# A change to a kernel

A Trainium2 kernel in Tile for eight cores. Each change is traced through the code before it is run; then its result is given, and at the end why.

## The inputs

From the reference program:

~~~python
D_MODEL = 1024
BATCH = 1
SEQ = 1024
DEPTH = 1
D_MIX = D_MODEL
D_SSM = D_MIX // 2
SSM_GROUP = 16
N_SSM_GROUPS = D_SSM // SSM_GROUP
SSM_STATE = 64
N_DIR = 2
DT_MIN = 1e-3
DT_MAX = 1e-1
N_HEADS = 8
QK_NOPE_DIM = 64
QK_ROPE_DIM = 32
V_HEAD_DIM = 64
D_ATTN = N_HEADS * V_HEAD_DIM
Q_LORA_RANK = 256
KV_LORA_RANK = 128
ROPE_THETA = 10000.0
Q_BLOCK = 128
D_IN = D_SSM + Q_LORA_RANK + KV_LORA_RANK + QK_ROPE_DIM
N_EXPERTS = 64
TOP_K = 6
N_EXPERT_GROUPS = 8
TOPK_GROUPS = 4
D_EXPERT = 256
N_SHARED = 1
ROUTED_SCALE = 2.5
EXPERT_BLOCK = 128
DEEPNORM_ALPHA = (2 * DEPTH) ** 0.25
DEEPNORM_BETA = (8 * DEPTH) ** -0.25
LN_EPS = 1e-5
RMS_EPS = 1e-6
kernel_name = "hybrid_s5_mla_moe_deepnorm_encoder"
~~~

The reference program's inputs, by name, type and shape, before any split over the cores:

~~~text
x: bfloat16 [1, 1024, 1024]
w_in: bfloat16 [1, 1024, 928]
lam_re: bfloat16 [1, 2, 32, 64]
lam_im: bfloat16 [1, 2, 32, 64]
log_dt: bfloat16 [1, 2, 32]
b_re: bfloat16 [1, 2, 32, 64, 16]
b_im: bfloat16 [1, 2, 32, 64, 16]
c_re: bfloat16 [1, 2, 32, 16, 64]
c_im: bfloat16 [1, 2, 32, 16, 64]
d_skip: bfloat16 [1, 512]
w_glu: bfloat16 [1, 512, 512]
b_glu: bfloat16 [1, 512]
q_norm_g: bfloat16 [1, 256]
w_uq: bfloat16 [1, 256, 768]
kv_norm_g: bfloat16 [1, 128]
w_ukv: bfloat16 [1, 128, 1024]
w_o: bfloat16 [1, 1024, 1024]
ln1_g: bfloat16 [1, 1024]
ln1_b: bfloat16 [1, 1024]
w_router: bfloat16 [1, 1024, 64]
router_bias: bfloat16 [1, 64]
we_gate: bfloat16 [1, 64, 1024, 256]
we_up: bfloat16 [1, 64, 1024, 256]
we_down: bfloat16 [1, 64, 256, 1024]
ws_gate: bfloat16 [1, 1024, 256]
ws_up: bfloat16 [1, 1024, 256]
ws_down: bfloat16 [1, 256, 1024]
ln2_g: bfloat16 [1, 1024]
ln2_b: bfloat16 [1, 1024]
~~~

## The kernel

This version passes the check below. Parts that the changes do not touch are left out, as marked.

~~~python
import math
import numpy as np
import ml_dtypes
from concourse import bass, mybir
from concourse.libnrt import PhysicalAddress, get_dma_mask_from_physical, logical_to_physical_core_id
F32 = mybir.dt.float32
BF = mybir.dt.bfloat16
FH = mybir.dt.float16
I32 = mybir.dt.int32
ALU = mybir.AluOpType
AF = mybir.ActivationFunctionType
AX = mybir.AxisListType
GROUPS = [list(range(8))]
# ... lines 14 to 17 left out
NS = 128
# ... lines 19 to 45 left out
    slot = (1024.0 + np.arange(128))[:, None]
# ... lines 47 to 53 left out
def kernel(tc, ins, outs):
# ... lines 55 to 58 left out
    with tc.sbuf_pool(name="w", bufs=1) as wp, \
            tc.tile_pool(name="dram", bufs=1, space=bass.MemoryType.DRAM) as dp, \
# ... lines 61 to 63 left out
def _body(tc, ins, outs, dram, wp, dp, pp):
    nc = tc.nc
    V, G, A, T, SP = nc.vector, nc.gpsimd, nc.scalar, nc.tensor, nc.sync
# ... lines 67 to 69 left out
    def psA(name):
        return pp.tile([128, 2, 512], F32, name=name, tag="A", bufs=2)
    def psB(shape, dt, name):
        return pp.tile(shape, dt, name=name, tag="B", bufs=4)
    def wt(shape, dt, name):
        return wp.tile(shape, dt, name=name)
    def k2(shape, dt, name):
        return wp.tile(shape, dt, name=name, tag="k2", bufs=20)
    def k1(shape, dt, name):
        return wp.tile(shape, dt, name=name, tag="k1", bufs=8)
    def k4(shape, dt, name):
        return wp.tile(shape, dt, name=name, tag="k4", bufs=19)
    def b16(shape, dt, name):
        return wp.tile(shape, dt, name=name, tag="b16", bufs=2)
    def push(cc, sem, src_of, dst_of, dsts=range(8), wide=False):
        for arm in tc.SwitchCoreId([mybir.EngineType.Pool], n=NARMS):
            me = arm.logical % 8
            pieces = {}
            for r in dsts:
# ... lines 89 to 93 left out
                pieces.setdefault(mask, []).append((
                    [bass.Src(src_of(me, r))], [bass.Dst(dst_of(me, r), rid=pa.rid, pnc=pa.pnc, write_sem=sem.sem)]))
            moves = [bass.RemoteDMATransfer(dma_engine_mask=m, pieces=p) for m, p in pieces.items()]
            cc.remote_dma_fused(moves)
# ... lines 98 to 101 left out
    def kpn(nm, *ix):
        a = ins[nm][0]
# ... lines 104 to 109 left out
    SP.dma_start(out=xo[:].unsqueeze(1), in_=xv[:, bass.ds(pid, 1), :])
    X = b16([128, 8, 1024], BF, "X")
# ... lines 112 to 117 left out
    w_uq = k4([128, 2, 768], BF, "w_uq")
# ... lines 119 to 125 left out
    csall = k1([128, 8, 32], F32, "csall")
# ... lines 127 to 129 left out
    A.dma_start(out=fc[:], in_=f_d[:])
    A.dma_start(out=prm[0:4].rearrange("g (d n) -> g d n", d=2), in_=ins["lam_re"][0].rearrange("d g n -> g d n"))
    A.dma_start(out=prm[4:8].rearrange("g (d n) -> g d n", d=2), in_=ins["lam_im"][0].rearrange("d g n -> g d n"))
    A.dma_start(out=prm[8:12].rearrange("g (d n) -> g d n", d=2),
                in_=ins["log_dt"][0].rearrange("d g -> g d").unsqueeze(2).to_broadcast([4, 2, 64]),
# ... lines 135 to 139 left out
    A.dma_start(out=prm[12:16].rearrange("g (j p) -> g j p", j=8),
                in_=ins["d_skip"][0].rearrange("(g p) -> g p", g=4).unsqueeze(1).to_broadcast([4, 8, 16]))
    zt = wp.tile([128, 1024], BF, name="zt", tag="yr")
    G.dma_start(out=gq[:], in_=ins["q_norm_g"][0].rearrange("(kb kp) -> kp kb", kp=128), allow_slow_non_contiguous=True)
    for k, nm in enumerate(("c_re", "c_im")):
        G.dma_start(out=cri[:, k], in_=ins[nm][0].rearrange("d g p n -> (g p) d n"))
    G.dma_start(out=gkv[:], in_=ins["kv_norm_g"][0].rearrange("(l o) -> l o", o=1), allow_slow_non_contiguous=True)
    for k, nm in enumerate(("b_re", "b_im")):
        for d in range(2):
            A.dma_start(out=bri[64 * d:64 * d + 64, k], in_=ins[nm][0, d].rearrange("g n p -> n g p"))
# ... lines 150 to 152 left out
    w_glu = k4([128, 4, 512], BF, "w_glu")
# ... lines 154 to 158 left out
    vec = {}
    for nm in ("ln1_g", "ln1_b"):
        vec[nm] = wt([128, 1024], BF, nm)
        SP.dma_start(out=vec[nm][:], in_=ins[nm][0].partition_broadcast(128))
    rbias = wt([128, 64], BF, "rbias")
    SP.dma_start(out=rbias[:], in_=ins["router_bias"][0].partition_broadcast(128))
    w_r = k1([128, 8, 64], BF, "w_r")
    SP.dma_start(out=w_r[:], in_=kpn("w_router"))
    part = dp.tile([1152, 1024], BF, name="part")
# ... lines 168 to 171 left out
    for b in range(9):
        SP.dma_start(out=part[128 * b:128 * b + 128, :], in_=zt[:])
    ws_d = k4([128, 2, 1024], BF, "ws_d")
    SP.dma_start(out=ws_d[:], in_=kpn("ws_down"))
    we_g, we_u, we_d = [], [], []
    def load_expert(e, big=False):
        t3 = b16([128, 4, 2048], BF, f"we{e}") if big else None
        for i, (lst, nm, kb, n) in enumerate(((we_g, "we_gate", 8, 256), (we_u, "we_up", 8, 256), (we_d, "we_down", 2, 1024))):
            if big:
                t = t3[:, i, :].rearrange("p (k n) -> p k n", k=kb)
            else:
                t = k4([128, kb, n], BF, f"{nm}{e}")[:]
            SP.dma_start(out=t, in_=kpn(nm, e))
            lst.append(t)
    for e in range(3):
        load_expert(e)
    idF, ex, slot1024 = fc[:, 0:128], fc[:, 128:265], fc[:, 265:266]
    idB, lm1, iota_b, idAh, idAl, onesB = (bc[:, 128 * i:128 * i + 128] for i in range(6))
    idH, rowid = hc[:, 0:128], hc[:, 128:192]
# ... lines 191 to 196 stand in the diff
    G.memset(mhalf[:], -0.5)
    mone = wt([128, 4], F32, "mone")
    G.memset(mone[:], -1.0)
    Zb = k4([128, 2, 4, 15, 16], BF, "Zb")
    V.memset(Zb[:], 0.0)
    Hp = wt([128, 2, 4, 129], BF, "Hp")
# ... lines 203 to 208 left out
    ukn = k1([128, 512], BF, "ukn")
    uq = w_uq[:].rearrange("p k (h e) -> p k h e", h=8)
    wn = []
    def warm(n, src=bc):
        wn.append(n)
        pw_ = pp.tile([128, 2, 512], F32, name=f"warm{len(wn)}", tag="A", bufs=2)
        for i in range(n):
            T.matmul(pw_[:, i % 2, :], src[:, 0:128], src[:, 0:512], start=True, stop=True)
    warm(9, zt)
# ... lines 218 to 220 left out
    Kn = k4([128, 8, 128], F32, "Kn")
# ... lines 222 to 228 left out
    kr = k1([128, 8, 32], F32, "kr")
    junk = k1([128, 256], F32, "junk")
    t1 = wt([128, 8, 16], F32, "rt1")
    t2 = wt([128, 8, 16], F32, "rt2")
    st = {}
    def turn_x(j):
        src = xo[:] if j is None else X[:, j, :]
        pt = pp.tile([128, 8, 128], BF, name=f"ptx{j}", tag="A", bufs=2)
        for k in range(8):
            T.transpose(pt[:, k, :], src[:, 128 * k:128 * k + 128], idB)
# ... lines 239 to 242 left out
        if j in (1, 3, 6):
            A.copy(XTs[j][:], pt[:])
        else:
            V.tensor_copy(out=XTs[j][:], in_=pt[:])
    def proj(j):
        pk = psB([128, 224], F32, f"pk{j}")
        for k in range(8):
            T.matmul(pk[:], XTs[j][:, k, :], wk[:, k], start=k == 0, stop=k == 7)
        V.tensor_copy(out=KV[:, j, :], in_=pk[:])
    def kpost(j):
        A.activation(junk[:, 0:128], KV[:, j, 0:128], AF.Square, accum_out=rr[:, j:j + 1])
    def kpost_u(q):
        A.copy(U[:, :, q:q + 4, :], KV[:, q:q + 4, 160:224].rearrange("c j (g p) -> c g j p", g=4))
    t3, t4 = t1[:, 0:4], t2[:, 0:4]
    def rope(V, dst, srcs, cc, ss, u1, u2):
        a, b = srcs[:, :, 0:16], srcs[:, :, 16:32]
        V.tensor_tensor(out=u1, in0=a, in1=cc, op=ALU.mult)
        V.tensor_tensor(out=u2, in0=b, in1=ss, op=ALU.mult)
        V.tensor_tensor(out=dst[:, :, 0:16], in0=u1, in1=u2, op=ALU.subtract)
        V.tensor_tensor(out=u1, in0=a, in1=ss, op=ALU.mult)
        V.tensor_tensor(out=u2, in0=b, in1=cc, op=ALU.mult)
        V.tensor_tensor(out=dst[:, :, 16:32], in0=u1, in1=u2, op=ALU.add)
    def kstats(q, n=4):
        V.tensor_scalar(out=rr[:, q:q + n], in0=rr[:, q:q + n], scalar1=1.0 / 128, scalar2=RMS_EPS,
                        op0=ALU.mult, op1=ALU.add)
        G.tensor_tensor(out=rr[:, q:q + n], in0=rr[:, q:q + n], in1=mhalf[:, 0:n], op=ALU.pow)
    def krope(q, E):
        s = slice(q, q + 4)
# ... lines 271 to 273 left out
        E.tensor_tensor(out=k3[:, s, 32:64], in0=kr[:, s], in1=k3[:, s, 0:32], op=ALU.subtract)
    def kropeT(q):
        pt = psB([96, 4, 128], BF, f"ptk3{q}")
        for i in range(4):
            T.transpose(pt[:, i, :], k3[:, q + i, :], idB)
        A.copy(KRT[:, 128 * q:128 * q + 512], pt[:].rearrange("r j c -> r (j c)"))
    def knorm(q):
        V.tensor_tensor(out=Kn[:, q:q + 4, :], in0=KV[:, q:q + 4, 0:128],
                        in1=rr[:, q:q + 4].unsqueeze(2).to_broadcast([128, 4, 128]), op=ALU.mult)
    def kturn(q):
        pt = psB([128, 4, 128], F32, f"ptk{q}")
        for i in range(4):
            T.transpose(pt[:, i, :], Kn[:, q + i, :], idF)
        kh = KTh[:, 128 * q:128 * q + 512]
        A.copy(kh, pt[:].rearrange("l i c -> l (i c)"))
        V.tensor_tensor(out=KTl[:, 128 * q:128 * q + 512], in0=pt[:].rearrange("l i c -> l (i c)"), in1=kh,
                        op=ALU.subtract)
    def kv16(q):
        A.copy(V16[:, q:q + 4, :], Kn[:, q:q + 4, :])
# ... lines 293 to 306 left out
        pt = psB([128, 16], BF, "ptprm")
        T.transpose(pt[:], prm[:], idB[0:16, 0:16])
        V.tensor_copy(out=P[:], in_=pt[:])
        A.activation(dt, P[:, 8:12], AF.Exp)
        G.tensor_scalar(out=lr, in0=P[:, 0:4], scalar1=-1e-4, scalar2=None, op0=ALU.min)
        G.tensor_tensor(out=rho, in0=lr, in1=dt, op=ALU.mult)
        G.tensor_tensor(out=Em[:], in0=ex[:, 0:9].unsqueeze(1).to_broadcast([128, 4, 9]),
                        in1=rho.unsqueeze(2).to_broadcast([128, 4, 9]), op=ALU.mult)
        A.activation(Em[:], Em[:], AF.Exp)
        G.tensor_tensor(out=tq, in0=li, in1=dt, op=ALU.mult)
        G.tensor_scalar(out=tq, in0=tq, scalar1=float(1.0 / (2 * math.pi)), scalar2=None, op0=ALU.mult)
        G.tensor_scalar(out=rq, in0=tq, scalar1=MAGIC, scalar2=None, op0=ALU.add)
        G.tensor_scalar(out=rq, in0=rq, scalar1=MAGIC, scalar2=None, op0=ALU.subtract)
        G.tensor_tensor(out=tq, in0=tq, in1=rq, op=ALU.subtract)
# ... lines 321 to 334 left out
        G.tensor_scalar(out=cosn[:, :, 0:9], in0=cosn[:, :, 0:9], scalar1=-2.0, scalar2=1.0, op0=ALU.mult, op1=ALU.add)
        G.tensor_tensor(out=Are[:], in0=Em[:], in1=cosn[:, :, 0:9], op=ALU.mult)
        G.tensor_tensor(out=Aim[:], in0=Em[:], in1=sinn[:, :, 0:9], op=ALU.mult)
        G.tensor_scalar(out=nAim[:], in0=Aim[:], scalar1=-1.0, scalar2=None, op0=ALU.mult)
# ... lines 339 to 353 left out
        G.tensor_tensor(out=den, in0=lr, in1=lr, op=ALU.mult)
        G.tensor_tensor(out=w1, in0=li, in1=li, op=ALU.mult)
        G.tensor_tensor(out=den, in0=den, in1=w1, op=ALU.add)
        G.tensor_tensor(out=den, in0=den, in1=mone[:], op=ALU.pow)
        G.tensor_scalar(out=a1, in0=ar, scalar1=-1.0, scalar2=None, op0=ALU.add)
        G.tensor_tensor(out=w1, in0=a1, in1=lr, op=ALU.mult)
        G.tensor_tensor(out=w2, in0=ai, in1=li, op=ALU.mult)
        G.tensor_tensor(out=w1, in0=w1, in1=w2, op=ALU.add)
        G.tensor_tensor(out=kre, in0=w1, in1=den, op=ALU.mult)
        G.tensor_tensor(out=w1, in0=ai, in1=lr, op=ALU.mult)
        G.tensor_tensor(out=w2, in0=a1, in1=li, op=ALU.mult)
        G.tensor_tensor(out=w1, in0=w1, in1=w2, op=ALU.subtract)
        G.tensor_tensor(out=kim, in0=w1, in1=den, op=ALU.mult)
# ... lines 367 to 370 left out
        G.tensor_tensor(out=Bb[:, 0], in0=bri[:, 0], in1=krb, op=ALU.mult)
        G.tensor_tensor(out=bt[:], in0=bri[:, 1], in1=kib, op=ALU.mult)
        G.tensor_tensor(out=Bb[:, 0], in0=Bb[:, 0], in1=bt[:], op=ALU.subtract)
        G.tensor_tensor(out=Bb[:, 1], in0=bri[:, 1], in1=krb, op=ALU.mult)
        G.tensor_tensor(out=bt[:], in0=bri[:, 0], in1=kib, op=ALU.mult)
        G.tensor_tensor(out=Bb[:, 1], in0=Bb[:, 1], in1=bt[:], op=ALU.add)
        G.tensor_copy(out=Zb[:, :, :, 7, :], in_=Bb[:])
# ... lines 378 to 388 left out
        pt = psB([128, 2, 64], BF, "ptc")
        for k in range(2):
            T.transpose(pt[:, k, :], cri[:, k], idB[0:64, 0:64])
        V.tensor_copy(out=Cc[:], in_=pt[:].rearrange("q k (g p) -> q k g p", g=4))
# ... lines 393 to 414 left out
        pt = psB([128, 4, 128], BF, "ptu")
# ... lines 416 to 419 left out
        pt = psB([128, 2, 4, 128], BF, "ptw")
# ... lines 421 to 442 left out
    def ssm_tt():
        A.copy(Tt[:], st["pT"][:])
    def ssm_mul(src, k):
        a, b = (src[:, 0], src[:, 1]) if k == 0 else (src[:, 1], src[:, 0])
        V.tensor_tensor(out=h[2 * k], in0=a, in1=rc, op=ALU.mult)
        G.tensor_tensor(out=h[2 * k + 1], in0=b, in1=rs, op=ALU.mult)
    def ssm_add(dst, k, sub):
        V.tensor_tensor(out=dst, in0=h[2 * k], in1=h[2 * k + 1], op=ALU.subtract if sub else ALU.add)
    def ssm_scan(k):
        V.tensor_tensor_scan(out=gs[:, k].rearrange("q g c -> q (g c)"), data0=dec.rearrange("q g c -> q (g c)"),
                             data1=gin[:, k].rearrange("q g c -> q (g c)"), initial=0.0, op0=ALU.mult, op1=ALU.add)
    def ssm_hr():
        V.tensor_copy(out=Hr[0:64], in_=Hp[0:64, :, :, 0:128])
        V.tensor_copy(out=Hr[64:128], in_=Hp[64:128, :, :, 127::-1])
    def ssm_y():
        py = psB([128, 4, 128], F32, "py")
# ... lines 459 to 462 left out
        V.tensor_copy(out=ysend[:].rearrange("c i (g p) -> c g i p", g=4), in_=py[:].rearrange("c g (i p) -> c g i p", i=8))
    ssq = wt([128, 1], F32, "ssq")
    cqn = k1([128, 256], F32, "cqn")
# ... lines 466 to 468 left out
    qr = k1([128, 8, 32], F32, "qr")
    QRT = k2([96, 8, 128], BF, "QRT")
    ukT = k1([128, 4, 128], BF, "ukT")
    qnh = k1([128, 4, 128], BF, "qnh")
    qnl = k1([128, 4, 128], BF, "qnl")
    QAh = k2([128, 8, 128], BF, "QAh")
    QAl = k2([128, 8, 128], BF, "QAl")
    def q_proj():
        pq = psB([128, 256], F32, "pq")
# ... lines 478 to 480 left out
        V.tensor_scalar(out=ssq[:], in0=ssq[:], scalar1=1.0 / 256, scalar2=RMS_EPS, op0=ALU.mult, op1=ALU.add)
        G.tensor_tensor(out=ssq[:], in0=ssq[:], in1=mhalf[:, 0:1], op=ALU.pow)
        st["pq"] = pq
    def q_cqn():
        pq = st["pq"]
        V.tensor_scalar(out=cqn[:], in0=pq[:], scalar1=ssq[:, 0:1], scalar2=None, op0=ALU.mult)
    def q_turn():
        V.tensor_copy(out=gqf[:], in_=gq[:])
        pt = psB([128, 2, 128], F32, "ptq")
        for k in range(2):
            T.transpose(pt[:, k, :], cqn[:, 128 * k:128 * k + 128], idF)
        for k in range(2):
            A.activation(cqh[:, k, :], pt[:, k, :], AF.Copy, scale=gqf[:, k:k + 1])
        st["ptq"] = pt
    def q_cql():
        pt = st["ptq"]
        for k in range(2):
            V.scalar_tensor_tensor(out=cql[:, k, :], in0=pt[:, k, :], scalar=gqf[:, k:k + 1], in1=cqh[:, k, :],
                                   op0=ALU.mult, op1=ALU.subtract)
    def q_w():
        G.tensor_copy(out=gkf[:], in_=gkv[:])
        G.tensor_scalar(out=gks[:], in0=gkv[:], scalar1=sc, scalar2=None, op0=ALU.mult)
        for k in range(2):
            G.tensor_copy(out=uqn[:, k].rearrange("p (h e) -> p h e", h=8), in_=uq[:, k, :, 0:64])
    def q_up():
        pn = psB([128, 4, 128], F32, "pn")
# ... lines 507 to 512 left out
        A.copy(qnh[:], pn[:])
        V.tensor_tensor(out=qnl[:], in0=pn[:], in1=qnh[:], op=ALU.subtract)
    def uk_copy():
        G.tensor_copy(out=ukn[:].rearrange("p (h e) -> p h e", h=8), in_=w_ukv[:, :, 0:64])
    def uk_turn():
        pt = psB([128, 4, 128], BF, "ptuk")
        for hp in range(4):
            T.transpose(pt[:, hp, :], ukn[:, 128 * hp:128 * hp + 128], idB)
        A.copy(ukT[:], pt[:])
    def q_rope():
        pr = psB([128, 8, 32], F32, "pr")
# ... lines 524 to 528 left out
        cqs = csown[:, 0, 0:16].unsqueeze(1).to_broadcast([128, 8, 16])
        sqs = csown[:, 0, 16:32].unsqueeze(1).to_broadcast([128, 8, 16])
        rope(V, qr[:], pr, cqs, sqs, t1[:], t2[:])
        V.tensor_scalar(out=q3[:, :, 0:32], in0=qr[:], scalar1=sc, scalar2=None, op0=ALU.mult)
        V.tensor_copy(out=q3[:, :, 32:64], in_=q3[:, :, 0:32])
        V.scalar_tensor_tensor(out=q3[:, :, 64:96], in0=qr[:], scalar=sc, in1=q3[:, :, 0:32], op0=ALU.mult,
                               op1=ALU.subtract)
    def q_abs_h():
        for par in range(2):
            st["pa", par] = pa = psB([128, 4, 128], F32, f"pa{par}")
            b0 = 64 * par
            for hp in range(4):
                for n, s in enumerate((qnh, qnl)):
                    T.matmul(pa[:, hp, :], ukT[b0:b0 + 64, hp, :], s[b0:b0 + 64, hp, :], start=n == 0, stop=n == 1)
        for par in range(2):
            A.activation(QAh[:, par:8:2, :], st["pa", par][:], AF.Copy, scale=gks[:, 0:1])
    def q_abs_l():
        for par in range(2):
            V.scalar_tensor_tensor(out=QAl[:, par:8:2, :], in0=st["pa", par][:], scalar=gks[:, 0:1],
                                   in1=QAh[:, par:8:2, :], op0=ALU.mult, op1=ALU.subtract)
    def q_ropeT():
        pt = psB([96, 8, 128], BF, "ptq3")
# ... lines 551 to 556 stand in the diff
    turn_x(0)
    turn_x(1)
    q_cqn()
    ssm_phase()
    ssm_c()
    proj(0)
# ... lines 563 to 601 left out
    A.activation(warm_[:], mhalf[0:1, 0:1], AF.Exp)
    q_rope()
    warm(4)
    knorm(4)
    krope(4, V)
    q_ropeT()
    kropeT(0)
    warm(2)
    q_abs_l()
# ... lines 611 to 616 stand in the diff
    kv16(4)
    ssm_w(0, G)
    ssm_w(1, G)
    ssm_g(0)
    ssm_g(1)
    RV = wp.tile([128, 2, 4, 23, 16], BF, name="RV", tag="k6")
# ... lines 623 to 626 left out
    Tt = k1([128, 4, 128], BF, "Tt")
    Ut = k1([128, 4, 128], BF, "Ut")
    gin = k4([128, 2, 4, 128], F32, "gin")
    gs = k4([128, 2, 4, 128], F32, "gs")
    ls = k4([128, 2, 4, 128], F32, "ls")
    h01 = k4([128, 2, 4, 128], F32, "h01")
    h23 = k4([128, 2, 4, 128], F32, "h23")
    dec = k2([128, 4, 128], F32, "dec")
    Hr = k2([128, 2, 4, 128], BF, "Hr")
    h = [h01[:, 0], h01[:, 1], h23[:, 0], h23[:, 1]]
    dec = dec[:]
# ... lines 638 to 644 stand in the diff
    sums = wt([128, 8], F32, "sums")
    oT = k2([128, 8, 128], FH, "oT")
    rinv = wt([128, 8], F32, "rinv")
    rbs = k4([128, 8, 128], F32, "rbs")
    dg = k1([128, 4, 128], FH, "dg")
    onesH = wt([128, 128], FH, "onesH")
    V.memset(onesH[:], 1.0)
    S, Pm, PT, po = {}, {}, {}, {}
    def score(hh):
        S[hh] = ps = psA(f"s{hh}")
        for half in range(2):
            cols = slice(512 * half, 512 * half + 512)
            T.matmul(ps[:, half, :], QAh[:, hh, :], KTh[:, cols], start=True, stop=False)
            T.matmul(ps[:, half, :], QAh[:, hh, :], KTl[:, cols], start=False, stop=False)
            T.matmul(ps[:, half, :], QAl[:, hh, :], KTh[:, cols], start=False, stop=False)
            T.matmul(ps[:, half, :], QRT[:, hh, :], KRT[:, cols], start=False, stop=True)
        nm = wp.tile([128, 1], F32, name=f"nm{hh}", tag="nm", bufs=3)
        V.reduce_max(out=nm[:], in_=ps[:], axis=AX.XY, negate=True)
        Pm[hh] = k2([128, 8, 128], FH, f"Pm{hh}")
        A.activation(Pm[hh][:].rearrange("q j c -> q (j c)"), ps[:].rearrange("q a c -> q (a c)"), AF.Exp,
                     bias=nm[:, 0:1], accum_out=sums[:, hh:hh + 1])
    def turn_p(hh, dve=False):
        pt = psB([128, 8, 128], FH, f"ptp{hh}")
# ... lines 668 to 672 left out
        else:
            A.copy(PT[hh][:], pt[:])
    def pv(hh):
        hg = hh // 4
        if hh % 4 == 0:
            po[hg] = psB([128, 4, 128], F32, f"po{hg}")
        for j in range(8):
            T.matmul(po[hg][:, hh % 4, :], V16[:, j, :], PT[hh][:, j, :], start=j == 0, stop=j == 7)
    def oT_(hg):
            hs = slice(4 * hg, 4 * hg + 4)
            V.scalar_tensor_tensor(out=oT[:, hs, :], in0=po[hg][:], scalar=gkf[:, 0:1], in1=rbs[:, hs, :],
                                   op0=ALU.mult, op1=ALU.mult)
    def norm(hg):
        hs = slice(4 * hg, 4 * hg + 4)
        V.reciprocal(out=rinv[:, hs], in_=sums[:, hs])
        G.tensor_tensor(out=dg[:], in0=idH.unsqueeze(1).to_broadcast([128, 4, 128]),
                        in1=rinv[:, hs].unsqueeze(2).to_broadcast([128, 4, 128]), op=ALU.mult)
    def norm_b(hg):
        hs = slice(4 * hg, 4 * hg + 4)
        pr = psB([128, 4, 128], F32, f"rb{hg}")
        T.matmul(pr[:], onesH[:], dg[:], start=True, stop=True)
        A.copy(rbs[:, hs, :], pr[:])
    def heads_out(hg):
        if hg == 0:
            st["paT"] = psB([128, 4, 128], F32, "paT")
        for hh in range(4 * hg, 4 * hg + 4):
            b0 = 64 * (hh % 2)
            T.matmul(st["paT"][b0:b0 + 64, hh // 2, :], w_ukv[:, hh, 64:128], oT[:, hh, :], start=True, stop=True)
        A.copy(aT[:, 2 * hg:2 * hg + 2, :], st["paT"][:, 2 * hg:2 * hg + 2, :])
    g12 = k4([128, 2, 512], F32, "g12")
    g1, g2 = g12[:, 0], g12[:, 1]
    sg = k1([128, 512], BF, "sg")
    sgT = k1([128, 4, 128], BF, "sgT")
    s2 = k1([128, 512], BF, "s2")
    sT = k1([128, 4, 128], BF, "sT")
    y = yrecv[:].rearrange("c r f -> c (r f)")
    aT = k1([128, 4, 128], FH, "aT")
# ... lines 710 to 712 left out
    V.tensor_scalar(out=rc, in0=rc, scalar1=-2.0, scalar2=1.0, op0=ALU.mult, op1=ALU.add)
    score(1)
    V.tensor_copy(out=dec, in_=Em[:, :, 8].unsqueeze(2).to_broadcast([128, 4, 128]))
# ... lines 716 to 746 left out
    with tc.collective(replica_groups=GROUPS, shared_outs=[yrecv[:]], sems=1) as cc:
        (sem,) = cc.sems
        push(cc, sem, lambda me, r: ysend[:, r, :], lambda me, r: yrecv[:, me, :])
        cc.wait_inc(sem, ALL, acquire=[yrecv[:]])
# ... lines 751 to 759 left out
    V.tensor_tensor(out=g1, in0=y, in1=y, op=ALU.mult)
    V.tensor_scalar(out=g1, in0=g1, scalar1=0.044715, scalar2=1.0, op0=ALU.mult, op1=ALU.add)
    V.tensor_tensor(out=g1, in0=g1, in1=y, op=ALU.mult)
    A.activation(g2, g1, AF.Tanh, scale=float(math.sqrt(2 / math.pi)))
    score(7)
    V.scalar_tensor_tensor(out=sg[:], in0=g2, scalar=1.0, in1=y, op0=ALU.add, op1=ALU.mult)
# ... lines 766 to 768 left out
    pt = psB([128, 4, 128], BF, "ptsg")
    for k in range(4):
        T.transpose(pt[:, k, :], sg[:, 128 * k:128 * k + 128], idB)
    A.activation(sgT[:], pt[:], AF.Copy, scale=0.5)
    norm(1)
    pm = [psA(f"mix{i}")[:, 0, :] for i in range(2)]
    def mix_x(half):
        for k in range(4):
            for idn in (idAh, idAl):
                T.matmul(pm[half][:, 128 * k:128 * k + 128], XTo[:, 4 * half + k, :], idn, start=k == 0 and idn is idAh, stop=False)
    def mix_a(ks):
        for half in range(2):
            for k in ks:
                T.matmul(pm[half], aT[:, k, :], w_o[:, 4 + k, 512 * half:512 * half + 512], start=False, stop=False)
# ... lines 783 to 786 left out
    pz = psB([128, 512], F32, "pz")
# ... lines 788 to 790 left out
    A.activation(g2, pz[:], AF.Tanh, scale=0.5)
# ... lines 792 to 794 left out
    V.scalar_tensor_tensor(out=s2[:], in0=g2, scalar=1.0, in1=sg[:], op0=ALU.add, op1=ALU.mult)
# ... lines 796 to 798 left out
    pt = psB([128, 4, 128], BF, "pts2")
    for k in range(4):
        T.transpose(pt[:, k, :], s2[:, 128 * k:128 * k + 128], idB)
    A.activation(sT[:], pt[:], AF.Copy, scale=0.25)
    mix_a((2, 3))
    for half in range(2):
# ... lines 805 to 812 stand in the diff
        rs_ = wt([128, 1], F32, nm + "rs")
        V.tensor_scalar(out=rs_[:], in0=mv[:, 1:2], scalar1=LN_EPS, scalar2=None, op0=ALU.add)
        G.tensor_tensor(out=rs_[:], in0=rs_[:], in1=mhalf[:, 0:1], op=ALU.pow)
        return mv, rs_
# ... lines 817 to 857 stand in the diff
        chf = cho[:].rearrange("t g e -> t (g e)")
        V.tensor_tensor(out=chf, in0=scr[:], in1=rbias[:], op=ALU.add)
        m8 = wt([128, 8, 8], F32, "m8")
        for g in range(8):
            V.max(out=m8[:, g, :], in_=cho[:, g, :])
        gsc = wt([128, 8], F32, "gsc")
        V.tensor_tensor(out=gsc[:], in0=m8[:, :, 0], in1=m8[:, :, 1], op=ALU.add)
        g8 = wt([128, 8], F32, "g8")
        V.max(out=g8[:], in_=gsc[:])
        gm = wt([128, 8], F32, "gm")
        V.tensor_scalar(out=gm[:], in0=gsc[:], scalar1=g8[:, 3:4], scalar2=1.0, op0=ALU.is_ge, op1=ALU.subtract)
        V.scalar_tensor_tensor(out=cho[:], in0=gm[:].unsqueeze(2).to_broadcast([128, 8, 8]), scalar=1e30, in1=cho[:],
                               op0=ALU.mult, op1=ALU.add)
        e8 = wt([128, 8], F32, "e8")
        V.max(out=e8[:], in_=chf)
        selb = wt([128, 64], BF, "selb")
        V.tensor_scalar(out=selb[:], in0=chf, scalar1=e8[:, 5:6], scalar2=None, op0=ALU.is_ge)
        ppos = psB([128, 2, 64], F32, "ppos")
        for k, m in enumerate((lm1, onesB)):
# ... lines 877 to 879 left out
        V.scalar_tensor_tensor(out=tw[:], in0=selb[:], scalar=1.0, in1=scr[:], op0=ALU.mult, op1=ALU.mult, accum_out=den2[:])
        V.tensor_scalar(out=den2[:], in0=den2[:], scalar1=1e-20, scalar2=None, op0=ALU.add)
        e3 = lambda t: t.rearrange("t (d e) -> t d e", d=8)
        V.scalar_tensor_tensor(out=sdv[:, 0], in0=e3(selb[:]), scalar=-4096.0, in1=e3(ppos[:, 0, :]),
                               op0=ALU.mult, op1=ALU.add)
        V.reciprocal(out=den2[:], in_=den2[:])
        V.tensor_scalar(out=sdv[:, 1], in0=e3(tw[:]), scalar1=den2[:, 0:1], scalar2=2.5, op0=ALU.mult, op1=ALU.mult)
        V.tensor_copy(out=sdv[:, 2], in_=e3(ppos[:, 1, :]))
        SP.dma_start(out=gate[1:2, :], in_=snd[0:1, 0, 0:2, :])
        load_expert(7, True)
# ... lines 890 to 895 stand in the diff
            w = wsgu[:, f // 2]
            for k in range(8):
                T.matmul(pg[:, f, :], w[:, k, 128 * (f % 2):128 * (f % 2) + 128], x1hT[:, k, :], start=k == 0, stop=k == 7)
    shared_up((0, 1))
    sil = wp.tile([128, 2, 128], F32, name="sil", tag="sil", bufs=2)
# ... lines 901 to 907 stand in the diff
    posb = wt([128, 8, 8], BF, "posb")
    V.scalar_tensor_tensor(out=posb[:], in0=rcv[:, :, 0, :], scalar=4096.0, in1=incl[:].rearrange("t e r -> t r e"),
                           op0=ALU.add, op1=ALU.add)
    v4 = val[:].rearrange("t (r e) k -> t r e k", r=8)
    V.tensor_copy(out=v4[:, :, :, 1], in_=rcv[:, :, 1, :])
    V.tensor_tensor(out=v4[:, :, :, 2], in0=rcv[:, :, 1, :], in1=v4[:, :, :, 1], op=ALU.subtract)
    NE = 8
# ... lines 915 to 917 left out
    def lists_a(e):
        ohs[e] = k2([128, 8, NS], BF, f"oh{e}")
        V.tensor_tensor(out=ohs[e][:], in0=iota_b.unsqueeze(1).to_broadcast([128, 8, NS]),
                        in1=posb[:, :, e:e + 1].to_broadcast([128, 8, NS]), op=ALU.is_equal)
    def lists_b(e):
        pidx = psB([128, 3], F32, f"pidx{e}")
        for r in range(8):
            T.matmul(pidx[:], ohs[e][:, r, :], val[:, 8 * r + e, :], start=r == 0, stop=r == 7)
        V.tensor_scalar(out=ii[:, e:e + 1], in0=pidx[:, 0:1], scalar1=2048.0, scalar2=slot1024, op0=ALU.add, op1=ALU.min)
        V.reduce_sum(out=wg[:, e:e + 1], in_=pidx[:, 1:3], axis=AX.X)
# ... lines 928 to 930 left out
        G.indirect_dma_start(out=xg[e][:], out_offset=None, in_=x1all[:],
                             in_offset=bass.IndirectOffsetOnAxis(ap=ii[:, e:e + 1], axis=0))
# ... lines 933 to 938 left out
    warm(4)
    gather(1)
    V.tensor_tensor(out=hT[:], in0=sil[:], in1=pg[:, 2:4, :], op=ALU.mult)
# ... lines 942 to 944 left out
    def turn_g(e):
        pt = pp.tile([128, 8, 128], BF, name=f"ptg{e}", tag="A", bufs=2)
        for k in range(8):
            T.transpose(pt[:, k, :], xg[e][:, 128 * k:128 * k + 128], idB)
        xgT[e] = k2([128, 8, 128], BF, f"xgT{e}")
        (A.copy if e > 1 else V.tensor_copy)(out=xgT[e][:], in_=pt[:])
    def up(e):
        pg_ = psB([128, 4, 128], F32, f"pg{e}")
# ... lines 953 to 959 left out
        hTs[e] = wp.tile([128, 2, 128], BF, name=f"hT{e}", tag="hT", bufs=2)
        V.tensor_tensor(out=hTs[e][:], in0=s_[:], in1=pg_[:, 2:4, :], op=ALU.mult)
    def down(e):
        yp = psA(f"yp{e}")
        for half in range(2):
            for k in range(2):
                T.matmul(yp[:, half, :], hTs[e][:, k, :], we_d[e][:, k, 512 * half:512 * half + 512],
                         start=k == 0, stop=k == 1)
        yb = k2([128, 1024], BF, f"yb{e}")
        A.activation(yb[:], yp[:].rearrange("t h n -> t (h n)"), AF.Copy, scale=wg[:, e:e + 1])
        G.indirect_dma_start(out=part[:], out_offset=bass.IndirectOffsetOnAxis(ap=ii[:, e:e + 1], axis=0),
                             in_=yb[:], in_offset=None, compute_op=ALU.add)
    NX = 64
# ... lines 973 to 986 left out
    we_gate_, we_up_, we_down_ = (ins[nm][0] for nm in ("we_gate", "we_up", "we_down"))
    def pick_a():
        V.tensor_tensor(out=left[:], in0=incl[:, :, 7], in1=base[:], op=ALU.subtract)
        V.max(out=mx8[:], in_=left[:])
        V.max_index(out=ix8[:], in_max=mx8[:], in_values=left[:])
    def pick_b():
        V.tensor_copy(out=ixf[:], in_=ix8[:, 0:1])
        V.tensor_scalar(out=mask[:], in0=ex[:, 0:8], scalar1=ixf[:, 0:1], scalar2=None, op0=ALU.is_equal)
        mb = mask[:].unsqueeze(1).to_broadcast([128, 8, 8])
        V.scalar_tensor_tensor(out=px[:], in0=rcv[:, :, 0, :], scalar=4096.0, in1=incl[:].rearrange("t e r -> t r e"),
                               op0=ALU.add, op1=ALU.add)
        V.tensor_tensor(out=px[:], in0=px[:], in1=base[:].unsqueeze(1).to_broadcast([128, 8, 8]), op=ALU.subtract)
        V.tensor_tensor(out=px[:], in0=px[:], in1=mb, op=ALU.mult)
        V.reduce_sum(out=posx[:], in_=px[:], axis=AX.X)
        V.tensor_copy(out=posxb[:], in_=posx[:])
    def pick_c(nx):
        mb = mask[:].unsqueeze(1).to_broadcast([128, 8, 8])
# ... lines 1004 to 1007 left out
        V.scalar_tensor_tensor(out=base[:], in0=mask[:], scalar=float(nx), in1=base[:], op0=ALU.mult, op1=ALU.add)
    def pick_oh(oh, nx):
        V.tensor_tensor(out=oh, in0=iota_b[:, 0:nx].unsqueeze(1).to_broadcast([128, 8, nx]),
                        in1=posxb[:].unsqueeze(2).to_broadcast([128, 8, nx]), op=ALU.is_equal)
    def pick_idx(oh, nx, pidx):
        for r in range(8):
            T.matmul(pidx[0:nx, :], oh[:, r, :], vxh[:, r, :], start=r == 0, stop=r == 7)
        V.tensor_scalar(out=iix[0:nx], in0=pidx[0:nx, 0:1], scalar1=2048.0, scalar2=slot1024[0:nx], op0=ALU.add, op1=ALU.min)
        V.reduce_sum(out=wgx[0:nx], in_=pidx[0:nx, 1:3], axis=AX.X)
# ... lines 1017 to 1019 left out
    def x_gather(dst, nx):
        G.indirect_dma_start(out=dst[0:nx, :], out_offset=None, in_=x1all[:],
                             in_offset=bass.IndirectOffsetOnAxis(ap=iix[0:nx, 0:1], axis=0))
    def x_turn(src, nx, pt, dst):
        for k in range(8):
            T.transpose(pt[:, k, 0:nx], src[0:nx, 128 * k:128 * k + 128], idB[0:nx, 0:nx])
# ... lines 1026 to 1034 left out
    def x_down(wts, h_, nx, yp, yb):
        for half in range(2):
            for k in range(2):
                T.matmul(yp[0:nx, half, :], h_[:, k, 0:nx], wts[2][:, k, 512 * half:512 * half + 512],
                         start=k == 0, stop=k == 1)
        A.activation(yb[0:nx, :], yp[0:nx].rearrange("t h n -> t (h n)"), AF.Copy, scale=wgx[0:nx, 0:1])
        G.indirect_dma_start(out=part[:], out_offset=bass.IndirectOffsetOnAxis(ap=iix[0:nx, 0:1], axis=0),
                             in_=yb[0:nx, :], in_offset=None, compute_op=ALU.add)
# ... lines 1043 to 1045 left out
    wx = []
    def load_x(i):
        kb = (8, 8, 2)[i]
        wx.append(k4([128, kb, 2048 // kb], BF, f"wex{i}")[:])
        SP.dma_start(out=wx[i], in_=weights_of(xreg)[i])
    def x_tiles(n):
# ... lines 1052 to 1065 stand in the diff
            turn_g(e + 1)
        if e + 3 < NE:
            lists_a(e + 3)
        if e == NE - 1:
            down(e - 1)
        up(e)
        if e + 3 < NE:
# ... lines 1073 to 1077 left out
            elif e == 4:
                for nm in ("ln2_g", "ln2_b"):
                    vec[nm] = k2([128, 1024], BF, nm)
                    SP.dma_start(out=vec[nm][:], in_=ins[nm][0].partition_broadcast(128))
        if e == 1:
            pick_b()
        elif e == 2:
# ... lines 1085 to 1106 stand in the diff
    V.tensor_tensor(out=left[:], in0=incl[:, :, 7], in1=base[:], op=ALU.subtract)
    V.tensor_tensor(out=gt[:], in0=left[:].unsqueeze(2).to_broadcast([128, 8, 8]),
                    in1=ex[:, 9:137:16].unsqueeze(1).to_broadcast([128, 8, 8]), op=ALU.is_gt)
    V.reduce_sum(out=nf[:], in_=gt[:].rearrange("t e q -> t (e q)"), axis=AX.X)
    V.tensor_copy(out=ni[:], in_=nf[:])
    nleft = nc.values_load(ni[0:1, 0:1], min_val=0, max_val=64)
    with tc.If(nleft > 0):
        sx, hx = x_tiles("l")
        wl = [k4([128, kb, 2048 // kb], BF, f"wel{i}")[:] for i, kb in enumerate((8, 8, 2))]
        ohl = k2([128, 8, NS], BF, "ohl")
        xl = k2([128, 1024], BF, "xl")
        xlT = k2([128, 8, 128], BF, "xlT")
        ybl = k2([128, 1024], BF, "ybl")
        with tc.For_i(0, nleft):
            pick_a()
            lreg = SP.value_load(ix8[0:1, 0:1], min_val=0, max_val=7)
            for t, w in zip(wl, weights_of(lreg)):
                SP.dma_start(out=t, in_=w)
# ... lines 1125 to 1157 stand in the diff
    with tc.collective(replica_groups=GROUPS, shared_outs=[oall[:]], sems=4) as cc:
        for arm in tc.SwitchCoreId([mybir.EngineType.Pool], n=NARMS):
            me = arm.logical % 8
            phys = logical_to_physical_core_id(arm.logical - me, arm.node_id_4)
            pa = PhysicalAddress.from_phys(phys, node_id=arm.node_id_4)
            mask = get_dma_mask_from_physical(arm.pa.phys, pa.phys)
            for half in range(2):
                cc.remote_dma(oall[:, me, hv[half]], ob[:, hv[half]], remote_sem=cc.sems[2 * (me // 4) + half], pid=pa.pnc,
                              routing_id=pa.rid, dma_engine_mask=mask)
            if me == 0:
                cc.wait_inc(cc.sems[0], 64, acquire=[oall[:, 0:4, hv[0]]])
        with tc.If(pid == 0):
            SP.dma_start(out=ov[:, 0, :], in_=ob[:])
            SP.dma_start(out=ov[:, 1:4, hv[0]], in_=oall[:, 1:4, hv[0]])
        for rs, half, si, n in ((slice(4, 8), 0, 2, 32), (slice(1, 4), 1, 1, 64), (slice(4, 8), 1, 3, 32)):
            for arm in tc.SwitchCoreId([mybir.EngineType.Pool], n=NARMS):
                if arm.logical % 8 == 0:
                    cc.wait_inc(cc.sems[si], n, acquire=[oall[:, rs.start // 4 * 4:rs.stop, hv[half]]])
            with tc.If(pid == 0):
                SP.dma_start(out=ov[:, rs, hv[half]], in_=oall[:, rs, hv[half]])
~~~

## The check

Each version is built for the chip and then run in the instruction-level simulator with its race detector on. The run must end, and the outputs must be finite and agree with the reference within bounds. A version can fail by a data race, a semaphore race, a deadlock, NaN or inf, wrong values, a read of memory that it has not written, or a refusal by the build. The simulator fills memory that was never written with NaN and refuses most reads of bytes that still belong to an earlier tile. Tile gives a tile its slot at its first write; tiles of one tag take their slots in the order in which the code first writes them, while other ready work may be reordered; a deadlock over slots is found when the kernel is built.

## Change 1, to the kernel above

~~~diff
--- before.py
+++ after.py
@@ -191,6 +191,8 @@
     w_rf = wt([128, 8, 64], F32, "w_rf")
     val = wt([128, 64, 3], FH, "val")
     smask = wt([128, 8, 8], F32, "smask")
+    cntT = wt([128, 8, 8], F32, "cntT")
+    bw = cntT[:].rearrange("t e r -> t (e r)")
     ones1 = wt([1, 128], BF, "ones1")
     V.memset(ones1[:], 1.0)
     mhalf = wt([128, 8], F32, "mhalf")
@@ -551,6 +553,26 @@
         for hh in range(8):
             T.transpose(pt[:, hh, :], q3[:, hh, :], idB)
         A.copy(QRT[:], pt[:])
+    def router_cols():
+        pt = psB([128, 2, 8], F32, "pgb")
+        for i, nm in enumerate(("ln1_g", "ln1_b")):
+            for k in range(8):
+                T.matmul(pt[:, i, k:k + 1], vec[nm][0:1, 128 * k:128 * k + 128], onesB[0:1, 0:1], start=True, stop=True)
+        st["gb"] = k1([128, 2, 8], F32, "gbcol")
+        A.copy(st["gb"][:], pt[:])
+    def router_w():
+        wgb = k4([128, 8, 2, 64], F32, "wgb")
+        onesF = k1([128, 128], F32, "onesF")
+        V.memset(onesF[:], 1.0)
+        for i in range(2):
+            G.tensor_tensor(out=wgb[:, :, i, :], in0=w_r[:], in1=st["gb"][:, i, :].unsqueeze(2).to_broadcast([128, 8, 64]),
+                            op=ALU.mult)
+        pt = psB([128, 2, 64], F32, "pwgb")
+        for k in range(8):
+            T.matmul(pt[:], onesF[:], wgb[:, k], start=k == 0, stop=k == 7)
+        V.scalar_tensor_tensor(out=w_rf[:], in0=pt[:, 0, :].unsqueeze(1).to_broadcast([128, 8, 64]), scalar=-1.0 / 1024,
+                               in1=wgb[:, :, 0, :], op0=ALU.mult, op1=ALU.add)
+        V.tensor_copy(out=bw, in_=pt[:, 1, :])
     ssm_turn()
     turn_x(None)
     q_proj()
@@ -611,6 +633,7 @@
     kturn(4)
     warm(3)
     kropeT(4)
+    router_cols()
     kpost_u(0)
     kpost_u(4)
     kv16(0)
@@ -638,7 +661,7 @@
     rc, rs = cosn[:, :, 9:137], sinn[:, :, 9:137]
     ysend = k2([128, 8, 64], F32, "ysend")
     yrecv = wp.tile([128, 8, 64], F32, name="yrecv", tag="yr")
-    G.tensor_copy(out=w_rf[:], in_=w_r[:])
+    router_w()
     G.tensor_copy(out=val[:, :, 0], in_=rowid)
     V.memset(smask[:], 1.0)
     V.memset(smask[:, :, 0:1], 0.0)
@@ -805,8 +828,8 @@
         for k in range(4):
             T.matmul(pm[half], sT[:, k, :], w_o[:, k, 512 * half:512 * half + 512], start=False, stop=k == 3)
     def norm_stats(src, nm):
-        s6 = wt([128, 2, 6], F32, nm + "st")
-        for i in range(2):
+        s6 = wt([128, len(src), 6], F32, nm + "st")
+        for i in range(len(src)):
             V.bn_stats(out=s6[:, i, :], in_=src[i])
         mv = wt([128, 2], F32, nm + "mv")
         V.bn_aggr(out=mv[:], in_=s6[:])
@@ -817,41 +840,41 @@
     tmp = [k2([128, 512], F32, f"lntmp{i}") for i in range(2)]
     x1 = [k2([128, 512], F32, f"x1_{i}") for i in range(2)]
     x1b = k2([128, 1024], BF, "x1b")
+    hS = [k2([128, 512], F32, f"hS{i}") for i in range(2)]
+    hST = [k2([128, 4, 128], F32, f"hST{i}") for i in range(2)]
     load_expert(6)
-    warm(14)
-    mv, rs1 = norm_stats(pm, "ln1")
-    for half in range(2):
-        cs_ = slice(512 * half, 512 * half + 512)
-        V.scalar_tensor_tensor(out=tmp[half][:], in0=pm[half], scalar=mv[:, 0:1], in1=vec["ln1_g"][:, cs_],
-                               op0=ALU.subtract, op1=ALU.mult)
     hv = [slice(0, 512), slice(512, 1024)]
     for i in range(2):
-        V.scalar_tensor_tensor(out=x1[i][:], in0=tmp[i][:], scalar=rs1[:, 0:1], in1=vec["ln1_b"][:, hv[i]],
-                               op0=ALU.mult, op1=ALU.add)
-        A.copy(x1b[:, hv[i]], x1[i][:])
-    x1T = [k2([128, 4, 128], F32, f"x1T{i}") for i in range(2)]
+        A.copy(hS[i][:], pm[i])
+    mv, rs1 = norm_stats([hS[0][:], hS[1][:]], "ln1")
+    for i in range(2):
+        pt = psB([128, 4, 128], F32, f"pth{i}")
+        for k in range(4):
+            T.transpose(pt[:, k, :], hS[i][:, 128 * k:128 * k + 128], idF)
+        A.copy(hST[i][:], pt[:])
+    for i in range(2):
+        V.scalar_tensor_tensor(out=tmp[i][:], in0=hS[i][:], scalar=mv[:, 0:1], in1=vec["ln1_g"][:, hv[i]],
+                               op0=ALU.subtract, op1=ALU.mult)
+    pl = psB([128, 64], F32, "pl")
+    for k in range(8):
+        T.matmul(pl[:], hST[k // 4][:, k % 4, :], w_rf[:, k, :], start=k == 0, stop=k == 7)
+    scr = wt([128, 64], F32, "scr")
     x1hT = k2([128, 8, 128], BF, "x1hT")
-    x1lT = k2([128, 8, 128], BF, "x1lT")
+    x1lo = k2([128, 1024], BF, "x1lo")
     snd = wt([128, 8, 3, 8], F32, "snd")
     rcv = wt([128, 8, 3, 8], F32, "rcv")
     sdv = snd[:].rearrange("t d k e -> t k d e")
     with tc.collective(replica_groups=GROUPS, shared_outs=[x1all[0:1024, :], rcv[:]], sems=2) as cc:
         semx, semr = cc.sems
+        V.scalar_tensor_tensor(out=x1[0][:], in0=tmp[0][:], scalar=rs1[:, 0:1], in1=vec["ln1_b"][:, hv[0]],
+                               op0=ALU.mult, op1=ALU.add)
+        A.copy(x1b[:, hv[0]], x1[0][:])
+        V.scalar_tensor_tensor(out=scr[:], in0=pl[:], scalar=rs1[:, 0:1], in1=bw, op0=ALU.mult, op1=ALU.add)
+        A.activation(scr[:], scr[:], AF.Exp, scale=-1.0)
+        V.scalar_tensor_tensor(out=x1[1][:], in0=tmp[1][:], scalar=rs1[:, 0:1], in1=vec["ln1_b"][:, hv[1]],
+                               op0=ALU.mult, op1=ALU.add)
+        A.copy(x1b[:, hv[1]], x1[1][:])
         incx = cc.remote_dma_broadcast_einops(x1all[0:1024, :], x1b[:], remote_sem=semx, repeat="R p f -> S (R p) f")
-        for i in range(2):
-            pt = psB([128, 4, 128], F32, f"ptx1{i}")
-            for k in range(4):
-                T.transpose(pt[:, k, :], x1[i][:, 128 * k:128 * k + 128], idF)
-            (A.copy if i else V.tensor_copy)(x1T[i][:], pt[:])
-        pl = psB([128, 64], F32, "pl")
-        for k in range(8):
-            T.matmul(pl[:], x1T[k // 4][:, k % 4, :], w_rf[:, k, :], start=k == 0, stop=k == 7)
-        scr = wt([128, 64], F32, "scr")
-        A.activation(scr[:], pl[:], AF.Exp, scale=-1.0)
-        for i in range(2):
-            ks = slice(4 * i, 4 * i + 4)
-            A.copy(x1hT[:, ks, :], x1T[i][:])
-            G.tensor_tensor(out=x1lT[:, ks, :], in0=x1T[i][:], in1=x1hT[:, ks, :], op=ALU.subtract)
         V.tensor_scalar(out=scr[:], in0=scr[:], scalar1=1.0, scalar2=None, op0=ALU.add)
         V.reciprocal(out=scr[:], in_=scr[:])
         cho = wt([128, 8, 8], F32, "cho")
@@ -890,6 +913,12 @@
         push(cc, semr, lambda me, r: snd[:, r], lambda me, r: rcv[:, me])
         cc.wait_inc(semr, ALL, acquire=[rcv[:]])
         cc.wait_inc(semx, incx, acquire=[x1all[0:1024, :]])
+    pt = psB([128, 8, 128], BF, "ptx1")
+    for k in range(8):
+        T.transpose(pt[:, k, :], x1b[:, 128 * k:128 * k + 128], idB)
+    A.copy(x1hT[:], pt[:])
+    for i in range(2):
+        G.tensor_tensor(out=x1lo[:, hv[i]], in0=x1[i][:], in1=x1b[:, hv[i]], op=ALU.subtract)
     pg = psB([128, 4, 128], F32, "psg")
     def shared_up(fs):
         for f in fs:
@@ -901,7 +930,6 @@
     A.activation(sil[:], pg[:, 0:2, :], AF.Silu)
     hT = k1([128, 2, 128], BF, "hT")
     incl = wt([128, 8, 8], F32, "incl")
-    cntT = wt([128, 8, 8], F32, "cntT")
     V.tensor_copy(out=cntT[:], in_=rcv[:, :, 2, :].rearrange("t r e -> t e r"))
     V.tensor_tensor_scan(out=incl[:].rearrange("t e r -> t (e r)"), data0=smask[:].rearrange("t e r -> t (e r)"),
                          data1=cntT[:].rearrange("t e r -> t (e r)"), initial=0.0, op0=ALU.mult, op1=ALU.add)
@@ -1052,14 +1080,14 @@
         return (wp.tile([128, 2, 128], F32, name=f"sil{n}", tag="sil", bufs=2),
                 wp.tile([128, 2, 128], BF, name=f"hT{n}", tag="hT", bufs=2))
     ohx = k1([128, 8, NX], BF, "ohx")
-    acc = []
-    def own(half):
-        acc.append(psB([128, 512], F32, f"acc{half}"))
+    acc = {}
+    cuts = [slice(0, 512), slice(512, 768), slice(768, 1024)]
+    def own(i):
+        acc[i] = psB([128, 512], F32, f"acc{i}")[:, 0:cuts[i].stop - cuts[i].start]
+        for n, (l, r) in enumerate(((idAh, x1b), (idAl, x1b), (idAh, x1lo))):
+            T.matmul(acc[i], l, r[:, cuts[i]], start=n == 0, stop=False)
         for k in range(2):
-            T.matmul(acc[half][:], hT[:, k, :], ws_d[:, k, 512 * half:512 * half + 512], start=k == 0, stop=False)
-        for k in range(4):
-            for src, idn in ((x1hT, idAh), (x1hT, idAl), (x1lT, idAh)):
-                T.matmul(acc[half][:, 128 * k:128 * k + 128], src[:, 4 * half + k, :], idn, start=False, stop=False)
+            T.matmul(acc[i], hT[:, k, :], ws_d[:, k, cuts[i]], start=False, stop=False)
     turn_g(0)
     for e in range(NE):
         if e + 1 < NE:
@@ -1085,22 +1113,24 @@
             pick_c(NX)
         elif e == 3:
             pick_oh(ohx[:], NX)
-            pick_idx(ohx, NX, psB([128, 3], F32, "pidxx"))
-            xgx = k2([128, 1024], BF, "xgx")
-            x_gather(xgx, NX)
-        elif e == 5:
+        elif e == 4:
             xgxT = k2([128, 8, 128], BF, "xgxT")
             sx, hx = x_tiles("x")
             x_turn(xgx, NX, pp.tile([128, 8, 128], BF, name="ptgx", tag="A", bufs=2), xgxT)
         if 0 < e < NE - 1:
             down(e - 1)
-        if e == 5:
+        if e == 3:
+            pick_idx(ohx, NX, psB([128, 3], F32, "pidxx"))
+            xgx = k2([128, 1024], BF, "xgx")
+            x_gather(xgx, NX)
+        elif e == 4:
             x_up(wx, xgxT, NX, psB([128, 4, 128], F32, "pgx"), sx, hx)
-        elif e == 6:
+        elif e == 5:
             x_down(wx, hx, NX, psA("ypx"), k2([128, 1024], BF, "ybx"))
+    own(1)
+    down(NE - 1)
     own(0)
-    down(NE - 1)
-    own(1)
+    own(2)
     gt = px
     nf = wt([128, 1], F32, "nf")
     ni = wt([128, 1], I32, "ni")
@@ -1125,33 +1155,31 @@
             pick_b()
             pick_c(NS)
             pick_oh(ohl[:], NS)
-            pick_idx(ohl, NS, psB([128, 3], F32, "pidxl"))
+            ypl = psA("ypl")
+            pick_idx(ohl, NS, ypl[:, 0, 0:3])
             x_gather(xl, NS)
             x_turn(xl, NS, pp.tile([128, 8, 128], BF, name="ptgl", tag="A", bufs=2), xlT)
             x_up(wl, xlT, NS, psB([128, 4, 128], F32, "pgl"), sx, hx)
-            x_down(wl, hx, NS, psA("ypl"), ybl)
+            x_down(wl, hx, NS, ypl, ybl)
     recv = b16([128, 8, 1024], BF, "recv")
-    warm(28)
-    with tc.collective(replica_groups=GROUPS, shared_outs=[recv[:]], shared_ins=[part[0:1024, :]], sems=2) as cc:
+    warm(30)
+    with tc.collective(replica_groups=GROUPS, shared_outs=[recv[:]], shared_ins=[part[0:1024, :]], sems=3) as cc:
         incs = []
-        for half in range(2):
-            cols = slice(512 * half, 512 * half + 512)
-            incs.append(cc.remote_dma_broadcast_einops(recv[:, :, cols], part[0:1024, cols], remote_sem=cc.sems[half],
+        for i, cols in enumerate(cuts):
+            incs.append(cc.remote_dma_broadcast_einops(recv[:, :, cols], part[0:1024, cols], remote_sem=cc.sems[i],
                                                        rearrange="R (S p) f -> S p R f"))
-        for half in range(2):
-            cols = slice(512 * half, 512 * half + 512)
-            cc.wait_inc(cc.sems[half], incs[half], acquire=[recv[:, :, cols]], acquire_for_writing=[part[0:1024, cols]])
+        for i, cols in enumerate(cuts):
+            cc.wait_inc(cc.sems[i], incs[i], acquire=[recv[:, :, cols]], acquire_for_writing=[part[0:1024, cols]])
             for r in range(8):
-                T.matmul(acc[half][:], idB, recv[:, r, cols], start=False, stop=r == 7)
-    tmp2 = [k2([128, 512], F32, f"lntmpb{i}") for i in range(2)]
+                T.matmul(acc[i], idB, recv[:, r, cols], start=False, stop=r == 7)
+    tmp2 = k4([128, 1024], F32, "lntmpb")
     ob = k2([128, 1024], BF, "ob")
-    mv, rs2 = norm_stats([acc[0][:], acc[1][:]], "ln2")
-    for half in range(2):
-        cs_ = slice(512 * half, 512 * half + 512)
-        V.scalar_tensor_tensor(out=tmp2[half][:], in0=acc[half][:], scalar=mv[:, 0:1], in1=vec["ln2_g"][:, cs_],
+    mv, rs2 = norm_stats([acc[0][:, 0:256], acc[0][:, 256:512], acc[1], acc[2]], "ln2")
+    for i, cols in enumerate(cuts):
+        V.scalar_tensor_tensor(out=tmp2[:, cols], in0=acc[i], scalar=mv[:, 0:1], in1=vec["ln2_g"][:, cols],
                                op0=ALU.subtract, op1=ALU.mult)
     for i in range(2):
-        V.scalar_tensor_tensor(out=ob[:, hv[i]], in0=tmp2[i][:], scalar=rs2[:, 0:1], in1=vec["ln2_b"][:, hv[i]],
+        V.scalar_tensor_tensor(out=ob[:, hv[i]], in0=tmp2[:, hv[i]], scalar=rs2[:, 0:1], in1=vec["ln2_b"][:, hv[i]],
                                op0=ALU.mult, op1=ALU.add)
     oall = b16([128, 8, 1024], BF, "oall")
     ov = outs[0][0].rearrange("(c r) d -> c r d", r=8)
~~~

### Trace

1. The diff, hunk by hunk.
 - `cntT` moves up; `bw` is a 64-column view of it.
 - `router_cols` and `router_w` are added: PSUM tag B tiles `pgb` and `pwgb`, k1 tiles `gbcol` and `onesF`, k4 tile `wgb`.
 - `router_cols()` is called after `kropeT(4)`; `router_w()` replaces the copy into `w_rf`.
 - `norm_stats` takes any number of pieces.
 - LN1 copies `pm` to `hS`, transposes it to `hST` and takes logits from it; `x1b` is written and broadcast inside the collective.
 - `x1hT` and `x1lo` are built after that collective.
 - `own` has three cuts: 512, 256 and 256 columns.
 - The extra expert tile runs one trip earlier.
 - In the leftover loop, `pidxl` lies in `ypl`.
 - The `recv` collective has three semaphores; `lntmpb` becomes one k4 tile.

2. Router algebra. Before, the logits were x1 · w with x1 = (h − mu)·rs·g + b. Now `w_rf` is g·w − colsum/1024 and mu = sum(h)/1024, so h · `w_rf` = (h − mu) · (g·w). `scr` = `pl`·`rs1` + `bw` then adds b · w. `onesF` is all ones, so `T.matmul(pt[:], onesF[:], wgb[:, k], ...)` over k = 0..7 leaves the full 1024-row sum on every partition. The scalar is `-1.0 / 1024`, and D_MODEL is 1024. `Exp` with scale −1, plus 1, then reciprocal is the same sigmoid as before. The algebra holds.

3. Does `gbcol` match the rows of `w_r`? The matmul takes `vec[nm][0:1, 128 * k:128 * k + 128]` as lhsT [1,128] and a [1,1] one, so the output [128,1] has partition p = element 128k + p. The old logits paired transposed block k with `w_rf[:, k]`, the same map. Each of the 16 matmuls has start=True in one bank. By the Trainium skill's PSUM page a start clears bits and not data, and no column is accumulated twice, so earlier columns survive.

4. Operands. GpSimd reads `w_r` and `gbcol`, both SBUF. VectorE reads `pt[:, 0, :]` from PSUM and `wgb` from SBUF, which is one PSUM tensor input. `pgb` reaches SBUF through `A.copy` before GpSimd touches it. `pwgb` is 128 fp32 and fits one bank. `pl` and `rs1` are written before `scr`. `wgb` is 8·2·64·4 = 4096 bytes, equal to a k4 slot such as [128,2,1024] BF; `onesF` is 512 bytes in k1.

5. Does `bw` clash with `cntT`? `bw` is written in `router_w` and read for `scr` inside the collective. `V.tensor_copy(out=cntT[:], ...)` comes after it on the same tile, so the framework orders write after read. Nothing else writes `cntT` between them in the printed lines.

6. Can `wgb` or `gbcol` stall on a slot? Among the printed k4 tiles with later readers at `router_w` are nine expert tiles, `ws_d`, `w_glu` and perhaps `Zb`; `gin`, `gs`, `ls`, `h01` and `h23` come after it. `wgb` is released by the `w_rf` and `bw` writes, which need nothing later in the code. Of the printed k1 tiles, `kr`, `qr` and `cqn` have served their readers by `router_cols`. Some k1 and k4 lines and the B tiles of the ssm phase are left out, so the total cannot be formed; nothing printed closes a cycle.

7. LN1. `A.copy(hS[i][:], pm[i])` moves fp32 after the last stop matmul. `norm_stats` gets two 512-column pieces and `s6` is [128,2,6]. `pth0`, `pth1` and `pl` take three B tiles in turn, each drained by a copy or by `scr`. `hST[k // 4][:, k % 4, :]` at k = 0, 4, 7 gives blocks 0, 4, 7, matching `w_rf[:, k, :]`. Removing `warm(14)` removes no wait that a result depends on.

8. The broadcast of `x1b` now follows both `A.copy(x1b[:, hv[i]], ...)` lines, so its source is written under that name first. `incx` is still waited on through `semx` before `x1all` is gathered. `x1b` is never written again, so the later transposes and `own` share it only as readers.

9. `x1hT` is made by eight BF transposes into [128,8,128] BF, 2048 bytes, one bank, then copied, all before `shared_up`. `x1lo` = `x1` − `x1b` runs on GpSimd from SBUF before `own`.

10. `own`. lhsT is `idAh`, alpha times identity, and rhs is `x1b[:, cuts[i]]` with tokens on partitions, so the output is alpha·x by token: the same three products as before, high·x1b, low·x1b and high·x1lo. The first has start=True over the whole width of its own bank, and the stop comes at r = 7 in the `recv` collective. The shared product is added with start=False onto set bits.

11. Extra expert. e=3: `pick_oh`, `down(2)`, then `pick_idx` and `x_gather`. e=4: `x_turn` reads `xgx`, defined at e=3; after `down(3)`, `x_up` writes `sx` and `hx`. Are all of `wx` loaded? The calls are left out, but a printed `elif e == 4` follows them under `e + 3 < NE`, which suggests they end by e=3. Tag hT has 2 slots: at e=5, `up(5)` wants a slot while hT4 and `hx` hold both. Is that a cycle? The slot is needed only by the VectorE write of hT5; the PE matmuls of `up(5)` write `pg5`, and `down(4)` follows them, reads hT4 and frees it. At e=6 `x_down` has freed `hx`. No cycle.

12. End banks. `acc` order is 1, 0, 2: three B slots held. In the leftover loop `pgl` takes the fourth. `pidxl` would have been a fifth, and it now sits in `ypl[:, 0, 0:3]`. Tag A holds `ypl` and `ptgl`, exactly 2. `x_down` restarts `ypl` with start=True, after VectorE has read the index columns of the same tile, an order that is tracked.

13. The `recv` collective. Cuts cover 0–512, 512–768 and 768–1024 without gap; each has its own semaphore and its own `incs[i]`, acquiring just its `recv` columns. LN2 statistics use four 256-column pieces of equal count, so `bn_aggr` weighs them evenly. `lntmpb` is 4096 bytes, and both halves `hv[i]` are written by the cuts before being read.

14. Weighing. No fault is found. The riskiest new access is the fourth B slot in the leftover loop, beside three held accumulators; `pick_idx(ohl, NS, ypl[:, 0, 0:3])` keeps it at four. The remaining doubt lies in slot counts around left-out lines in the ssm phase. The forecast is that the version passes.

Verdict before the run: it passes the check (chance of passing: 79 in 100).

### Result

The version passed the check.

## Why change 1 passed

A near version deadlocked:

~~~text
concourse.bass_interp.DeadlockException: Deadlock detected!
Tile pidxl_3270 (needed by I-3219, BassTileConditionalBlock from kernel.py::1143) is waiting for a slot of tag 'B' of pool 'ps' (bufs=4); only 3 of that tag's slots are held (by acc0_3187, acc1_3171, acc2_3193), but this control-flow block can't start until as many are free as its body uses.
If the tiles on a line above must be live at the same time, raise bufs= for their tag or give some of them another tag.
Core 0, ins I-3340, InstMatmult from kernel.py::218 deadlocked waiting for instruction I-3219, BassTileConditionalBlock from kernel.py::1143 to start in instruction I-3340
[cut]
~~~

From that version to this one:

~~~diff
--- before.py
+++ after.py
@@ -1156,9 +1156,10 @@
             pick_c(NS)
             pick_oh(ohl[:], NS)
-            pick_idx(ohl, NS, psB([128, 3], F32, "pidxl"))
+            ypl = psA("ypl")
+            pick_idx(ohl, NS, ypl[:, 0, 0:3])
             x_gather(xl, NS)
             x_turn(xl, NS, pp.tile([128, 8, 128], BF, name="ptgl", tag="A", bufs=2), xlT)
             x_up(wl, xlT, NS, psB([128, 4, 128], F32, "pgl"), sx, hx)
-            x_down(wl, hx, NS, psA("ypl"), ybl)
+            x_down(wl, hx, NS, ypl, ybl)
     recv = b16([128, 8, 1024], BF, "recv")
     warm(30)
~~~

The tightest place is PSUM tag B, with `bufs=4`. The new `own` opens three accumulators, where the earlier code opened two. All three stay open until the `recv` collective's matmuls with `stop=r == 7` and the LN2 reads that follow, so they are held across the leftover block, `with tc.If(nleft > 0)`.

The deciding rule comes from the message: a control-flow block "can't start until as many are free as its body uses". Three held slots leave one free. In the near version the printed body asked for two B tiles, `pidxl` and `pgl`. Its message names `pidxl_3270` and the holders `acc0_3187`, `acc1_3171` and `acc2_3193`. The holders are read after the block, so the slots could not come free first.

In the passing version `ypl = psA("ypl")` is made early, and `pick_idx(ohl, NS, ypl[:, 0, 0:3])` puts the three index columns in it. The body then asks tag B for `pgl` alone: three held plus one is four. Tag A is asked for `ptgl` and `ypl`, exactly its two buffers. VectorE reads the index columns before `x_down` overwrites `ypl` with `start=k == 0`, and both touch one tile, so Tile orders them.

The build deadlock produced no program. On the chip the passing version was not run.

The trace in hindsight. Step 12 decided it: three accumulators, `pgl` as the fourth B tile, and `pidxl` moved into `ypl`. It did not state that this block needs all its tag B slots free before it starts; the message adds that.

False in step 6: "released by the `w_rf` and `bw` writes". The `bw` copy reads `pt`, not `wgb`; the readers of `wgb` are the matmuls and the `w_rf` write. False in step 1: "The extra expert tile runs one trip earlier". `pick_idx` and `x_gather` stay at e == 3; turn and up move from 5 to 4, down from 6 to 5. Too wide in step 10: "over the whole width of its own bank". That holds for cut 0; the first matmuls of cuts 1 and 2 write 256 of their bank's 512 columns, which are all the columns that those accumulators use.

Step 6 on slot totals and on where `gin` and its neighbours are first written, step 10 on `idAh`, and step 11 on the `load_x` calls rested on left-out lines. The passing build settles the slot doubts, also for tag k2, which was not summed.

To carry over. When a change holds one more accumulator of a PSUM tag across a Tile control-flow block whose body does not use it, add the slots held by such tiles to the number of that tag's tiles that the block's body uses, and compare with `bufs`.
